# A change to a kernel

A Trainium2 kernel in Tile. Each change is traced through the code before it is run; then its result is given, and at the end why.

## The inputs

From the reference program:

~~~python
D_MODEL = 2048
BATCH = 1
SEQ = 256
DEPTH = 2
DEC_BATCH = 8
DEC_SEQ = 4
PAST_LEN = 2048
PAGE_SIZE = 128
S5_WIDTH = D_MODEL // 2
CONV_WIDTH = D_MODEL - S5_WIDTH
S5_GROUP_CH = 16
S5_GROUPS = S5_WIDTH // S5_GROUP_CH
S5_STATE = 64
IN_COLS = S5_WIDTH + 2 * CONV_WIDTH
CONV_K = 31
D_FF = (11 * D_MODEL) // 4
FFN_K = 3
PE_DIM = 256
LN_EPS = 1e-5
DT_MIN = 1e-3
DT_MAX = 1e-1
ALPHA = (2.0 * DEPTH) ** 0.25
BETA = (8.0 * DEPTH) ** -0.25
kernel_name = "hymba_s5_conformer_convffn_deepnorm_step"
~~~

The reference program's inputs, by name, type and shape:

~~~text
x_prompt: float32 [1, 256, 2048]
x_sample: float32 [8, 4, 2048]
state_s5_re: float32 [2, 8, 64, 64]
state_s5_im: float32 [2, 8, 64, 64]
cache_conv: float32 [2, 8, 30, 1024]
cache_ffn_conv: float32 [2, 8, 2, 11264]
p_prompt: float32 [2, 1, 256, 256]
p_sample: float32 [2, 8, 4, 256]
w_in: float32 [2, 2048, 3072]
s5_lam_re: float32 [2, 64, 64]
s5_lam_im: float32 [2, 64, 64]
s5_log_dt: float32 [2, 64]
s5_b_re: float32 [2, 64, 64, 16]
s5_b_im: float32 [2, 64, 64, 16]
s5_c_re: float32 [2, 64, 16, 64]
s5_c_im: float32 [2, 64, 16, 64]
s5_d: float32 [2, 64, 16]
s5_w_glu: float32 [2, 1024, 1024]
conv_w: float32 [2, 31, 1024]
conv_b: float32 [2, 1024]
conv_ln_g: float32 [2, 1024]
conv_ln_b: float32 [2, 1024]
w_out: float32 [2, 2048, 2048]
ln1_g: float32 [2, 2048]
ln1_b: float32 [2, 2048]
ffn_w_up: float32 [2, 2048, 11264]
ffn_conv_w: float32 [2, 3, 11264]
ffn_conv_b: float32 [2, 11264]
ffn_w_down: float32 [2, 5632, 2048]
ln2_g: float32 [2, 2048]
ln2_b: float32 [2, 2048]
pe_w: float32 [2, 256, 2048]
pe_w_gate: float32 [2, 2048, 2048]
ln3_g: float32 [2, 2048]
ln3_b: float32 [2, 2048]
~~~

## The kernel

This version passes the check below. Parts that the changes do not touch are left out, as marked.

~~~python
from contextlib import ExitStack
import concourse.bass as bass
import concourse.tile as tile
from concourse import mybir
from concourse.masks import make_identity
F32 = mybir.dt.float32
F32R = mybir.dt.float32r
I32 = mybir.dt.int32
AF = mybir.ActivationFunctionType
OP = mybir.AluOpType
P = 128
DM = 2048
KD = DM // P
SEQ = 256
NB = 8
NT = 4
TOK = SEQ + NB * NT
DEPTH = 2
GROUPS = 64
ST = 64
CIN = 16
NPAIR = GROUPS // 2
S5C = 8
CVC = 8
CK = 31
FF = 44
FH = (15, 15, 14)
PEK = 2
EPS = 1e-5
ALPHA = (2.0 * DEPTH) ** 0.25
CW = 30 + SEQ + 1
CS = CK - 1 + NT + 1
CBW = CW + NB * CS
STW = CBW - 3
EW = 2 + SEQ + NB * 6
TG = TOK // 3
UB = 8
SB = 8
SPLIT_AHEAD = 2
RAW_BUFS = 4
SUB_BUFS = 5
LO_BUFS = 4
S5_RATE = 2800.0
LOOK = 1
PRM = {}
# ... lines 46 to 51 left out
NPRM = _o
EPARTS = ((0, 1, 2), (3, 4, 5), (6, 7), (8, 9, 10), (11, 12, 13), (14, 15))
def _order(mat, ms, ks, g):
    ms, ks = list(ms), list(ks)
    out = [(mat, k, m) for k in ks for m in ms[:g]]
    for m in ms[g:]:
        out += [(mat, k, m) for k in ks]
    return out
def layer_phases():
    ph = [("u0", _order("w_in", range(4), range(KD), 4))]
# ... lines 62 to 86 left out
PHASES = layer_phases()
NBLK = sum(len(b) for _, b in PHASES)
NUNIT = NBLK // UB
assert NUNIT * UB == NBLK
class Core:
    def __init__(self, tc, a, ctx):
        self.tc, self.nc, self.a, self.ctx = tc, tc.nc, a, ctx
        self.bg = []
        self.lz, self.lz_n = None, 0
        self.pos = 0
        self.next_dma = 0
        self.next_hi = 0
        self.next_lo = 0
        self.raw = {}
        self.sub = {}
        self.nblk = DEPTH * NBLK
    def stream_dma(self, upto):
        upto = min(upto, self.nblk // UB - 1)
        while self.next_dma <= upto:
            u = self.next_dma
            t = self.wp.tile([P, UB * P], F32, tag="wraw", name="wraw", bufs=RAW_BUFS)
            self.nc.sync.dma_start(t, self.a["wts"][u])
            self.raw[u] = t
            self.next_dma += 1
    def stream_hi(self, upto):
        upto = min(upto, self.nblk // SB - 1)
        while self.next_hi <= upto:
            s = self.next_hi
            self.stream_dma(s + 1)
            hi = self.wp.tile([P, SB * P], F32R, tag="whi", name="whi", bufs=SUB_BUFS)
            self.nc.scalar.activation(hi, self.raw[s], AF.Copy)
            self.sub[s] = [hi]
            self.next_hi += 1
    def stream_lo(self, upto):
        upto = min(upto, self.nblk // SB - 1)
        while self.next_lo <= upto:
            s = self.next_lo
            self.stream_hi(s)
            lo = self.wp.tile([P, SB * P], F32R, tag="wlo", name="wlo", bufs=LO_BUFS)
            self.nc.vector.tensor_tensor(lo, self.raw.pop(s), self.sub[s][0].bitcast(F32), OP.subtract)
            self.sub[s].append(lo)
            self.next_lo += 1
            self.stream_dma(s + RAW_BUFS)
    def next_block(self):
        s, o = divmod(self.pos, SB)
        if o == 0:
            self.stream_hi(s + SPLIT_AHEAD + 1)
            self.stream_lo(s + SPLIT_AHEAD)
            self.sub.pop(s - 1, None)
            self.tick()
        hi, lo = self.sub[s]
        self.pos += 1
        return hi[:, o * P:(o + 1) * P], lo[:, o * P:(o + 1) * P]
    def start(self, gen, rate):
        b = [gen, rate, 0.0]
        self.bg.append(b)
        return b
    def tick(self):
        for b in list(self.bg):
            b[2] = min(b[2] + b[1], 2 * b[1])
            while b[2] > 0 and self.step(b):
                pass
    def step(self, b):
        try:
            cost = next(b[0])
        except StopIteration:
            if b in self.bg:
                self.bg.remove(b)
            return False
        if cost is None:
            return False
        b[2] -= cost
        return True
    def finish(self, b):
        while b in self.bg:
            self.step(b)
    def pipeline(self, n, stages):
        last = max(d for d, _ in stages)
        for t in range(n + last):
            for d, f in stages:
                if 0 <= t - d < n:
                    f(t - d)
            if t >= last:
                yield
    def lazy(self, gen):
        self.lz, self.lz_n = gen, 0
    def need(self, k):
        while self.lz is not None and self.lz_n <= k + LOOK:
            try:
                next(self.lz)
                self.lz_n += 1
            except StopIteration:
                self.lz = None
    def acc_tile(self):
        return self.ps.tile([P, 512], F32, tag="acc", name="acc", bufs=5)
# ... lines 182 to 184 left out
        for _, k, m in blocks:
            tot[m] = tot.get(m, 0) + 1
            seen[m] = 0
        for _, k, m in blocks:
# ... lines 189 to 200 left out
    def ln_begin(self, n):
        return {"n": n, "i": 0}
    def ln_tile(self, tag, bufs=1):
        return self.lp.tile([P, TOK], F32, tag=tag, name=tag, bufs=bufs)
    def ln_banks(self, st, n):
        if st["n"] != DM:
            return [self.acc_tile() for _ in range(n)]
        t = self.ps.tile([P, 2, 512], F32, tag="two", name="lnp", bufs=1)
        return [t[:, i] for i in range(n)]
    def ln_acc(self, st, v):
        nc = self.nc
        i = st["i"]
        if i == 0:
            cps = self.ln_banks(st, 1)[0]
            nc.tensor.matmul(cps[:, :TOK], self.ones_1, v, start=True, stop=True)
            st["c"], st["s1"], st["s2"] = self.ln_tile("ln_c"), self.ln_tile("ln_s1"), self.ln_tile("ln_s2")
            nc.scalar.activation(st["c"], cps[:, :TOK], AF.Copy, scale=1.0 / P)
        nc.vector.tensor_tensor(v, v, st["c"], OP.subtract)
        if i == 0:
            nc.scalar.activation(st["s2"], v, AF.Square)
            st["v0"] = v
        else:
            q = self.ln_tile("ln_q", 2)
            nc.scalar.activation(q, v, AF.Square)
            nc.vector.tensor_tensor(st["s1"], st["v0"] if i == 1 else st["s1"], v, OP.add)
            nc.vector.tensor_tensor(st["s2"], st["s2"], q, OP.add)
        st["i"] += 1
    def ln_finish(self, st, fill=None, keep=False):
# ... lines 229 to 231 left out
        V = nc.vector
# ... lines 233 to 240 left out
        q, h, y, t = [self.lp.tile([TG, 3], F32, tag=f"ln_n{k}", name=f"ln_n{k}", bufs=1) for k in range(4)]
        yi = self.lp.tile([TG, 3], I32, tag="ln_ni", name="ln_ni", bufs=1)
# ... lines 243 to 245 left out
        V.tensor_scalar(h, q, 0.5, None, op0=OP.mult)
        V.tensor_scalar(yi, q.bitcast(I32), 1, None, op0=OP.logical_shift_right)
        V.tensor_scalar(yi, yi, -1.0, 1597463007.0, op0=OP.mult, op1=OP.add)
        V.tensor_copy(y, yi.bitcast(F32))
        for _ in range(4):
# ... lines 251 to 254 left out
        dg = self.lp.tile([TG, 3, TG], F32, tag="ln_dg", name="ln_dg", bufs=1)
# ... lines 256 to 266 left out
    def ln_sub(self, st, v):
        nc = self.nc
        nc.vector.tensor_tensor(v, v, st["md"], OP.subtract)
    def ln_scale(self, st, v):
        t = self.ln_tile("ln_d", 2)
        self.nc.vector.tensor_tensor(t, v, st["r"], OP.mult)
        return t
    def split_hi(self, k, src, scale=1.0):
        self.nc.scalar.activation(self.xh[k], src, AF.Copy, scale=scale)
    def split_lo(self, k, src, scale=1.0):
        if scale == 1.0:
            self.nc.vector.tensor_tensor(self.xl[k], src, self.xh[k].bitcast(F32), OP.subtract)
        else:
            self.nc.vector.scalar_tensor_tensor(self.xl[k], src, scale, self.xh[k].bitcast(F32),
                                                op0=OP.mult, op1=OP.subtract)
    def split_x(self, k, src, scale=1.0):
        self.split_hi(k, src, scale)
        self.split_lo(k, src, scale)
    def xs(self, k):
        self.need(k)
        return self.xh[k], self.xl[k]
    def prm(self, name, i):
        if name in ("ln3_g", "ln3_b"):
            return self.ln3[:, self.layer, int(name == "ln3_b"), i:i + 1]
        o = PRM[name] + i
        return self.par[:, o:o + 1]
    def ln_layer(self, st, which, fill=None):
        nc = self.nc
        self.ln_finish(st, fill)
        gb = [(self.prm(f"ln{which}_g", m), self.prm(f"ln{which}_b", m)) for m in range(KD)]
        def norm(m):
            t = self.ln_scale(st, self.x32[m])
            g, b = gb[m]
            nc.scalar.activation(self.xh[m], t, AF.Identity, bias=b, scale=g)
            nc.scalar.activation(self.x32[m], t, AF.Identity, bias=b, scale=g)
        def low(m):
            nc.vector.tensor_tensor(self.xl[m], self.x32[m], self.xh[m].bitcast(F32), OP.subtract)
        self.lazy(self.pipeline(KD, ((0, lambda m: self.ln_sub(st, self.x32[m])), (1, norm), (3, low))))
    def setup(self, mp):
        nc, a = self.nc, self.a
        C = DEPTH * NPAIR
        V = nc.vector
        slots = []
        def slot():
            n = len(slots)
            t = mp.tile([P, 2 * TOK], F32, tag="sA" if n % 2 else "sB", name="su", bufs=5)
            slots.append(t)
            return t
        cur = [None, 9]
        def tl(w=C):
            k = -(-w // C)
            if cur[1] + k > 9:
                cur[0], cur[1] = slot(), 0
            o = cur[1] * C
            cur[1] += k
            return cur[0][:, o:o + w]
        par = tl(3 * C)
        nc.sync.dma_start(par, a["s5par"])
        lr, li, ld = par[:, 0:C], par[:, C:2 * C], par[:, 2 * C:3 * C]
        dt, x1, th, em1, s1 = tl(), tl(), tl(), tl(), tl()
        MG = 12582912.0
        def exp_parts(x, y, n, r, acc, si):
            V.tensor_scalar(y, x, -87.0, 88.0, op0=OP.max, op1=OP.min)
            V.tensor_scalar(n, y, 1.4426950408889634, MG, op0=OP.mult, op1=OP.add)
            V.tensor_scalar(n, n, -MG, None, op0=OP.add)
            V.scalar_tensor_tensor(r, n, -0.693145751953125, y, op0=OP.mult, op1=OP.add)
            V.scalar_tensor_tensor(r, n, -1.4286068203094172e-06, r, op0=OP.mult, op1=OP.add)
            V.tensor_scalar(acc, r, 1.0 / 40320.0, None, op0=OP.mult)
            for f in (5040.0, 720.0, 120.0, 24.0, 6.0, 2.0, 1.0):
                V.scalar_tensor_tensor(acc, acc, 1.0 / f, r, op0=OP.add, op1=OP.mult)
            V.tensor_scalar(si.bitcast(I32), n, 127.0, 8388608.0, op0=OP.add, op1=OP.mult)
            return acc, si
        w = [tl() for _ in range(5)]
        p, s = exp_parts(ld, *w)
        V.scalar_tensor_tensor(dt, p, 1.0, s, op0=OP.add, op1=OP.mult)
        V.tensor_tensor(x1, lr, dt, OP.mult)
        V.tensor_tensor(th, li, dt, OP.mult)
        yield 2000.0
        C1 = 0.159149169921875
        C2 = 0.15915494309189535 - C1
        thl, t1, t2, f = tl(), tl(), tl(), tl()
        thr = mp.tile([P, C], F32R, tag="yw", name="thr", bufs=1)
        V.tensor_copy(thr, th)
        thh = thr.bitcast(F32)
        V.tensor_tensor(thl, th, thh, OP.subtract)
        V.tensor_scalar(t1, thh, C1, None, op0=OP.mult)
        V.tensor_scalar(t2, t1, MG, -MG, op0=OP.add, op1=OP.add)
        V.tensor_tensor(t1, t1, t2, OP.subtract)
        V.tensor_scalar(t2, thh, C2, None, op0=OP.mult)
        V.scalar_tensor_tensor(t2, thl, 0.15915494309189535, t2, op0=OP.mult, op1=OP.add)
        V.tensor_tensor(f, t1, t2, OP.add)
        V.tensor_scalar(t2, f, MG, -MG, op0=OP.add, op1=OP.add)
        V.tensor_tensor(f, f, t2, OP.subtract)
        V.tensor_scalar(f, f, 0.49999997, -0.5, op0=OP.min, op1=OP.max)
        V.tensor_scalar(t1, f, 4294967296.0, None, op0=OP.mult)
        V.tensor_copy(self.fint, t1)
        yield 1700.0
        p, s = exp_parts(x1, *w)
        V.scalar_tensor_tensor(self.mag, p, 1.0, s, op0=OP.add, op1=OP.mult)
        V.tensor_tensor(em1, p, s, OP.mult)
        V.tensor_scalar(s1, s, -1.0, None, op0=OP.add)
        V.tensor_tensor(em1, em1, s1, OP.add)
        yield 2000.0
        sn, sh, cm, cs = tl(), tl(), tl(), tl()
        nc.scalar.activation(sn, f, AF.Sin, scale=6.283185307179586)
        nc.scalar.activation(sh, f, AF.Sin, scale=3.141592653589793)
        V.scalar_tensor_tensor(cm, sh, -2.0, sh, op0=OP.mult, op1=OP.mult)
        V.tensor_scalar(cs, cm, 1.0, None, op0=OP.add)
        V.tensor_tensor(self.abr, self.mag, cs, OP.mult)
        V.tensor_tensor(self.abi, self.mag, sn, OP.mult)
        nr, den, qr, qi = tl(), tl(), tl(), tl()
        V.tensor_tensor(nr, em1, cs, OP.mult)
        V.tensor_tensor(nr, nr, cm, OP.add)
# ... lines 380 to 387 left out
        V.tensor_tensor(qi, self.abi, lr, OP.mult)
        V.tensor_tensor(t1, nr, li, OP.mult)
        V.tensor_tensor(qi, qi, t1, OP.subtract)
        V.tensor_tensor(qi, qi, den, OP.mult)
        yield 2500.0
        tp = self.ps.tile([P, 512], F32, tag="one", name="tp", bufs=1)
        qt = mp.tile([C, 2, P], F32, tag="y5", name="qt", bufs=1)
        for i, q in enumerate((qr, qi)):
            nc.tensor.transpose(tp[:C, i * P:(i + 1) * P], q, self.ident)
        V.tensor_copy(qt, tp[:C, :2 * P].rearrange("p (i x) -> p i x", i=2))
        for i in range(2):
            nc.sync.dma_start(self.q_d[i], qt[:, i])
        mask2 = tl(2)
        nc.sync.dma_start(mask2, a["mask2"])
        assert len(slots) <= 5
        HC = S5C // 2
        W = HC * ST
        for l in range(DEPTH):
            for z in range(2):
                bt, qb, bb, w1 = slot(), slot(), slot(), slot()
                bt = bt[:, :2 * W].rearrange("p (i x) -> p i x", i=2)
                qb = qb[:, :2 * W].rearrange("p (i c s) -> p i c s", i=2, c=HC)
                bb = bb[:, :2 * W].rearrange("p (i x) -> p i x", i=2)
                w1 = w1[:, :W]
                nc.sync.dma_start(bt, a["s5b"][l][:, :, z * W:(z + 1) * W])
                for i in range(2):
                    src = self.q_d[i].rearrange("(l c x) y -> l c (x y)", l=DEPTH, c=S5C)[l]
                    src = src.rearrange("c (g p) -> g c p", g=8)[:, z * HC:(z + 1) * HC]
                    for g in range(8):
                        nc.sync.dma_start(qb[CIN * g:CIN * g + CIN, i],
                                          src[g:g + 1].to_broadcast([CIN, HC, ST]))
                qf = qb.rearrange("p i c s -> p i (c s)")
                V.tensor_tensor(bb[:, 0], qf[:, 0], bt[:, 0], OP.mult)
                V.tensor_tensor(w1, qf[:, 1], bt[:, 1], OP.mult)
                V.tensor_tensor(bb[:, 0], bb[:, 0], w1, OP.subtract)
                V.tensor_tensor(bb[:, 1], qf[:, 0], bt[:, 1], OP.mult)
                V.tensor_tensor(w1, qf[:, 1], bt[:, 0], OP.mult)
                V.tensor_tensor(bb[:, 1], bb[:, 1], w1, OP.add)
                yield 2000.0
                for gs in range(2):
                    bm = slot()[:, :2 * W].rearrange("p (c i s) -> p c i s", c=HC, i=2)
                    for i in range(2):
                        V.tensor_scalar(bm[:, :, i], bb[:, i].rearrange("p (c s) -> p c s", c=HC),
                                        mask2[:, gs:gs + 1], None, op0=OP.mult)
                    for i in range(2):
                        o = (2 * i + gs) * ST
                        nc.sync.dma_start(self.bm_d[l, z * HC:(z + 1) * HC, :, o:o + ST].rearrange("c p x -> p c x"),
                                          bm[:, :, i])
                yield 800.0
    def tables(self, l):
        nc = self.nc
        for i in range(NPAIR):
            col = l * NPAIR + i
            ph = self.tp.tile([P, TOK], I32, tag="ph", name="ph", bufs=1)
            pc = self.tp.tile([P, TOK], I32, tag="pc", name="pc", bufs=1)
            tb = self.tp.tile([P, 2, TOK], F32, tag="tb", name="tb", bufs=1)
            nc.gpsimd.tensor_tensor(ph, self.tix, self.fint[:, col:col + 1].to_broadcast([P, TOK]), OP.mult)
            nc.gpsimd.tensor_tensor(pc, ph, self.quart.to_broadcast([P, TOK]), OP.add)
            sc = 6.283185307179586 / 4294967296.0
            nc.scalar.activation(tb[:, 1], ph, AF.Sin, scale=sc)
            nc.scalar.activation(tb[:, 0], pc, AF.Sin, scale=sc)
            nc.sync.dma_start(self.tab_d[l, i], tb.rearrange("p a t -> p (a t)"))
            self.tabn[l] = i + 1
            yield 1400.0
    def s5(self, l, mp):
        nc, a = self.nc, self.a
        V, G = nc.vector, nc.gpsimd
        if l == 0:
            yield from self.setup(mp)
        tabs = self.tables(l)
        def tab_upto(i):
            while self.tabn[l] <= min(i, NPAIR - 1):
                next(tabs)
        tab_upto(1)
        fin = mp.tile([P, NPAIR, 2, 9], F32, name="fin", tag="fin")
        h0 = mp.tile([P, NPAIR, 2, NB], F32, name="h0", tag="stb", bufs=2)
        ah = fin[:, :, :, 0:NB]
        hw = mp.tile([P, NPAIR, NB], F32, name="hw", tag="y5")
        nc.sync.dma_start(h0, a["h0"][l])
        sl = slice(l * NPAIR, (l + 1) * NPAIR)
        shp = [P, NPAIR, NB]
        ar = self.abr[:, sl].rearrange("p (c o) -> p c o", o=1).to_broadcast(shp)
        ai = self.abi[:, sl].rearrange("p (c o) -> p c o", o=1).to_broadcast(shp)
        G.tensor_tensor(ah[:, :, 0], h0[:, :, 0], ar, OP.mult)
        G.tensor_tensor(hw, h0[:, :, 1], ai, OP.mult)
        G.tensor_tensor(ah[:, :, 0], ah[:, :, 0], hw, OP.subtract)
        G.tensor_tensor(ah[:, :, 1], h0[:, :, 1], ar, OP.mult)
        G.tensor_tensor(hw, h0[:, :, 0], ai, OP.mult)
        G.tensor_tensor(ah[:, :, 1], ah[:, :, 1], hw, OP.add)
        loads, bus = {}, {}
        def load(i):
            if i >= NPAIR:
                return
            c, q = divmod(i, 4)
            tab_upto(i + 3)
            tb = mp.tile([P, 2, TOK], F32, tag="stb", name="stb", bufs=2)
            nc.sync.dma_start(tb.rearrange("p a t -> p (a t)"), self.tab_d[l, i])
            nc.sync.dma_start(self.bpad[q][32 * q:32 * q + 32], self.bm_d[l, c, 32 * q:32 * q + 32])
            loads[i] = tb
        def decay(i):
            d0 = mp.tile([P, 2 * TOK], F32, tag="sd0", name="sd0", bufs=1)
            col = l * NPAIR + i
            nc.scalar.activation(d0.rearrange("p (r t) -> p r t", r=2),
                                 self.mask01.to_broadcast([P, 2, TOK]), AF.Copy, scale=self.mag[:, col:col + 1])
            return d0
        def inject(i):
            c, q = divmod(i, 4)
            bu = self.ps.tile([P, 2, 512], F32, tag="two", name="bu", bufs=1)
            for r in range(2):
                nc.tensor.matmul(bu[:, r, :TOK], self.bpad[q][:, r * P:(r + 1) * P], self.u32[c],
                                 start=True, stop=True)
            return bu
        def out_mat(c):
            ct = mp.tile([P, 3, P], F32, tag="sct", name="sct", bufs=1)
            nc.sync.dma_start(ct[:, 0:2], a["s5c"][l, c])
            nc.scalar.activation(ct[:, 2], ct[:, 0], AF.Copy, scale=-1.0)
            nc.scalar.activation(ct[:, 1], ct[:, 1], AF.Copy, scale=-1.0)
            return ct
        def project(c, ct, hs):
            y = self.ps.tile([P, 512], F32, tag="one", name="y", bufs=1)
            for j, (w, s, r) in enumerate(((0, 1, 0), (1, 1, 1), (1, 0, 0), (2, 0, 1))):
                for z in range(4):
                    nc.tensor.matmul(y[32 * z:32 * z + 32, :TOK], ct[:, w, 32 * z:32 * z + 32],
                                     hs[z][s][:, r], start=(j == 0), stop=(j == 3),
                                     tile_position=(0, 32 * z))
            return y
        def gelu(c, y):
            u = self.u32[c]
            y5 = mp.tile([P, TOK], F32, tag="y5", name="y5", bufs=1)
            w = mp.tile([P, TOK], F32, tag="yw", name="yw", bufs=1)
            V.scalar_tensor_tensor(y5, u, self.prm("s5_d", c), y[:, :TOK], op0=OP.mult, op1=OP.add)
            nc.scalar.activation(w, y5, AF.Square)
            V.tensor_scalar(w, w, 0.044715, 1.0, op0=OP.mult, op1=OP.add)
            V.tensor_tensor(w, w, y5, OP.mult)
            nc.scalar.activation(w, w, AF.Tanh, scale=0.7978845608028654)
            V.scalar_tensor_tensor(u, w, 1.0, y5, op0=OP.add, op1=OP.mult)
            self.gdone.append(c)
        def last(t):
            return t[:, SEQ - 1:TOK:NT]
        load(0)
        load(1)
        d0 = decay(0)
        while 0 not in self.u_ready:
            yield None
        bu = inject(0)
        yield 100.0
        hs, prev = [], None
        for i in range(NPAIR):
            c, q = divmod(i, 4)
            tb = loads.pop(i)
            if q == 0:
                ct = out_mat(c) if prev is None else None
            shp = [P, 2, TOK]
            cosb = tb[:, 0:1].to_broadcast(shp)
            sinb = tb[:, 1:2].to_broadcast(shp)
            A = mp.tile(shp, F32, tag="sA", name="sA", bufs=5)
            B = mp.tile(shp, F32, tag="sB", name="sB", bufs=5)
            V.tensor_tensor(A, bu[:, :, :TOK], cosb, OP.mult)
            V.tensor_tensor(B, bu[:, :, :TOK], sinb, OP.mult)
            V.tensor_tensor(A[:, 0], A[:, 0], B[:, 1], OP.add)
            V.tensor_tensor(A[:, 1], A[:, 1], B[:, 0], OP.subtract)
            first = A[:, :, SEQ:TOK].rearrange("p r (b t) -> p r b t", t=NT)[:, :, :, 0]
            V.tensor_tensor(first, first, ah[:, i], OP.add)
            if i + 1 < NPAIR:
                while (i + 1) // 4 not in self.u_ready:
                    yield None
                bu = inject(i + 1)
            yield 2200.0
            if prev is not None:
                y = project(*prev)
                ct = out_mat(c)
            Af = A.rearrange("p r t -> p (r t)")
            V.tensor_tensor_scan(Af, d0, Af, 0.0, OP.mult, OP.add)
            if i + 1 < NPAIR:
                d0 = decay(i + 1)
            V.tensor_tensor(B, A, cosb, OP.mult)
            V.tensor_tensor(A, A, sinb, OP.mult)
            load(i + 2)
            G.tensor_tensor(fin[:, i, 0], last(B[:, 0]), last(A[:, 1]), OP.subtract)
            G.tensor_tensor(fin[:, i, 1], last(A[:, 0]), last(B[:, 1]), OP.add)
            hs.append((A, B))
            yield 2050.0
            if prev is not None:
                gelu(prev[0], y)
                prev = None
                yield 1400.0
            if q == 3:
                prev, hs = (c, ct, hs), []
        gelu(prev[0], project(*prev))
        nc.sync.dma_start(a["fin"][l], fin)
    def mixer(self, l, ph):
        nc, a = self.nc, self.a
        V = nc.vector
        with self.tc.tile_pool(name="mx", bufs=1) as mp:
            self.u32 = [mp.tile([P, TOK], F32, name=f"u32_{c}", tag=f"u32_{c}") for c in range(S5C)]
            cvo = [mp.tile([P, TOK], F32, name=f"cvo_{c}", tag=f"cvo_{c}") for c in range(CVC)]
            self.u_ready, self.gdone = set(), []
            scan = self.start(self.s5(l, mp), S5_RATE)
            def ev_u(m, acc):
                nc.scalar.activation(self.u32[m], acc, AF.Copy)
                self.u_ready.add(m)
            self.run(ph["u0"], self.xs, ev_u)
            cst = self.ln_begin(CVC * P)
            stacks, cbuf = {}, {}
            def stack(j):
                cb = cbuf.pop(j)
                out = []
                for b in range(4):
                    t = mp.tile([P, STW], F32, tag="stack", name="stack", bufs=4)
                    for s in range(4):
                        nc.sync.dma_start(t[32 * s:32 * s + 32], cb[32 * b:32 * b + 32, s:s + STW])
                    out.append(t)
                nc.sync.dma_start(a["convo"][l, j], cb)
                cw = mp.tile([P, 4, 8, 32], F32, tag="cw", name="cw", bufs=1)
                nc.sync.dma_start(cw, a["convw"][l, j])
                stacks[j] = (out, cw)
            def window(t, off):
                w = t[:, off:off + (NB - 1) * CS + NT]
                return bass.AP(tensor=w.tensor, offset=w.offset, ap=[list(w.ap[0]), [CS, NB], [1, NT]])
            def conv(j):
                st, cw = stacks.pop(j)
                o = self.ps.tile([P, 512], F32, tag="one", name="cvps", bufs=1)
                for k in range(8):
                    for b in range(4):
                        nc.tensor.matmul(o[32 * b:32 * b + 32, :SEQ], cw[:, b, k], st[b][:, 4 * k:4 * k + SEQ],
                                         start=(k == 0), stop=False, tile_position=(0, 32 * b))
                    for b in range(4):
                        nc.tensor.matmul(o[32 * b:32 * b + 32, SEQ:TOK], cw[:, b, k], window(st[b], CW + 4 * k),
                                         start=False, stop=(k == 7), tile_position=(0, 32 * b))
                nc.scalar.activation(cvo[j], o[:, :TOK], AF.Identity, bias=self.prm("conv_b", j))
                self.ln_acc(cst, cvo[j])
            for j in range(CVC):
                cb = mp.tile([P, CBW], F32, tag="cbuf", name="cbuf", bufs=1)
                nc.sync.dma_start(cb, a["convi"][l, j])
                cbuf[j] = cb
                part = {}
                def ev(m, acc):
                    t = mp.tile([P, TOK], F32, tag="cvt", name="cvt", bufs=3)
                    if m < 16:
                        nc.scalar.activation(t, acc, AF.Copy, scale=0.5)
# ... lines 628 to 630 left out
                    v = part["v"]
                    V.scalar_tensor_tensor(cb[:, 30:30 + SEQ], t[:, :SEQ], 1.0, v[:, :SEQ],
                                           op0=OP.add, op1=OP.mult)
                    new = cb[:, CW:].rearrange("p (b t) -> p b t", t=CS)[:, :, CK - 1:CK - 1 + NT]
                    V.scalar_tensor_tensor(new, t[:, SEQ:].rearrange("p (b t) -> p b t", t=NT), 1.0,
                                           v[:, SEQ:].rearrange("p (b t) -> p b t", t=NT),
                                           op0=OP.add, op1=OP.mult)
                self.run(ph[f"p{j}"], self.xs, ev)
                if j:
                    conv(j - 1)
                stack(j)
                if j == 4:
                    self.run(ph["u1"], self.xs, ev_u)
            self.run(ph["u2"], self.xs, ev_u)
            conv(CVC - 1)
            self.run(ph["u3"], self.xs, ev_u)
            self.ln_finish(cst, keep=True)
            th = {}
            def c_norm(j):
                t = self.ln_scale(cst, cvo[j])
                nc.scalar.activation(cvo[j], t, AF.Identity, bias=self.prm("conv_ln_b", j),
                                     scale=self.prm("conv_ln_g", j))
                nc.scalar.activation(t, cvo[j], AF.Tanh, scale=0.5)
                th[j] = t
            def c_silu(j):
                V.scalar_tensor_tensor(cvo[j], th.pop(j), 1.0, cvo[j], op0=OP.add, op1=OP.mult)
                self.split_hi(j, cvo[j], 0.5)
            self.lazy(self.pipeline(CVC, ((0, lambda j: self.ln_sub(cst, cvo[j])), (1, c_norm), (2, c_silu),
                                          (3, lambda j: self.split_lo(j, cvo[j], 0.5)))))
            def ev_oc(m, acc):
                V.scalar_tensor_tensor(self.x32[m], self.x32[m], ALPHA, acc, op0=OP.mult, op1=OP.add)
                if m >= 4:
                    while self.gdone:
                        c = self.gdone.pop(0)
                        self.split_x(8 + c, self.u32[c])
# ... lines 666 to 670 left out
            def ev_g(m, acc):
                t = mp.tile([P, TOK], F32, tag="cvt", name="gt", bufs=3)
                nc.scalar.activation(t, acc, AF.Tanh, scale=0.25)
                V.scalar_tensor_tensor(t, t, 1.0, self.u32[m], op0=OP.add, op1=OP.mult)
                self.split_x(m, t, 0.25)
# ... lines 676 to 678 left out
            def ev_os(m, acc):
                V.tensor_tensor(self.x32[m], self.x32[m], acc, OP.add)
                self.ln_acc(st, self.x32[m])
            self.run(ph["os"], self.xs, ev_os)
        return st
    def load_p(self, l):
        nc = self.nc
        p32 = self.tp.tile([P, PEK, TOK], F32, name="p32", tag="tb", bufs=1)
        nc.sync.dma_start(p32, self.a["pt"][l])
        nc.scalar.activation(self.phi, p32, AF.Copy)
        nc.vector.tensor_tensor(self.plo, p32, self.phi.bitcast(F32), OP.subtract)
    def embed_part(self, ph, z, e):
        self.run(ph[f"e{z}"], lambda k: (self.phi[:, k], self.plo[:, k]),
                 lambda m, acc: self.nc.scalar.activation(e[m % 8], acc, AF.Copy, scale=0.5))
    def ffn(self, l, ph, st, e8):
        nc, a = self.nc, self.a
        V = nc.vector
        with self.tc.tile_pool(name="ff", bufs=1) as fp:
            NH = 2 * max(FH)
            ring = [fp.tile([P, EW], F32, name=f"fe{i}", tag=f"fe{i}") for i in range(3)]
# ... lines 699 to 701 left out
            hh = [fp.tile([P, TOK], F32R, name=f"hh{i}", tag=f"hh{i}") for i in range(nh)]
            hl = [fp.tile([P, TOK], F32R, name=f"hl{i}", tag=f"hl{i}") for i in range(nh)]
            tabs = self.start(self.tables(l + 1), 300.0) if l + 1 < DEPTH else None
            cnt = [0]
            half = {}
            def samp(t, o, n):
                return t[:, o:o + NB * 6].rearrange("p (b x) -> p b x", x=6)[:, :, :n]
            def ev_up(m, acc):
                e = ring[cnt[0] % 3]
                cnt[0] += 1
                j = m % FF
                z = 2 * (j - j0) + m // FF
                es = e[:, 2 + SEQ:].rearrange("p (b x) -> p b x", x=6)
                nc.gpsimd.tensor_copy(es[:, :, 0:2], cache[:, z])
                nc.scalar.activation(e[:, 2:2 + SEQ], acc[:, :SEQ], AF.Copy)
                nc.scalar.activation(es[:, :, 2:6], acc[:, SEQ:].rearrange("p (b t) -> p b t", t=NT), AF.Copy)
                o = fp.tile([P, EW], F32, tag="fo", name="fo", bufs=3)
                w = EW - 2
# ... lines 720 to 723 left out
                V.scalar_tensor_tensor(o[:, :w], e[:, 0:EW - 2], self.prm("ffn_conv_w0", m), o[:, :w],
                                       op0=OP.mult, op1=OP.add)
                nc.gpsimd.tensor_copy(stage[:, z, :, 0], e[:, SEQ:EW:6])
                nc.gpsimd.tensor_copy(stage[:, z, :, 1], e[:, SEQ + 1:EW:6])
                if m < FF:
                    half[j] = o
                    return
                g = half.pop(j)
                th = fp.tile([P, EW], F32, tag="fth", name="fth", bufs=3)
                nc.scalar.activation(th[:, :w], g[:, :w], AF.Tanh, scale=0.5)
                V.scalar_tensor_tensor(g[:, :w], th[:, :w], 1.0, g[:, :w], op0=OP.add, op1=OP.mult)
                h = th[:, :TOK]
                V.tensor_tensor(h[:, :SEQ], g[:, :SEQ], o[:, :SEQ], OP.mult)
                V.tensor_tensor(h[:, SEQ:].rearrange("p (b t) -> p b t", t=NT),
                                self.samp4(g), self.samp4(o), OP.mult)
                i = j - j0
                nc.scalar.activation(hh[i], h, AF.Copy, scale=0.5)
                V.scalar_tensor_tensor(hl[i], h, 0.5, hh[i].bitcast(F32), op0=OP.mult, op1=OP.subtract)
            self.ln_layer(st, 1, lambda z: self.embed_part(ph, z, e8))
            st = self.ln_begin(DM)
            def ev_d0(m, acc):
                V.scalar_tensor_tensor(self.x32[m], self.x32[m], ALPHA, acc, op0=OP.mult, op1=OP.add)
            def ev_dn(m, acc):
                V.tensor_tensor(self.x32[m], self.x32[m], acc, OP.add)
                if last:
                    self.ln_acc(st, self.x32[m])
            j0 = 0
            for h, n in enumerate(FH):
                last = h == len(FH) - 1
                cache = fp.tile([P, NH, NB, 2], F32, name="fcache", tag="fcache")
                nc.sync.dma_start(cache[:, :2 * n], a["ffni"][l][:, j0:j0 + n].rearrange("p j g b t -> p (j g) b t"))
                stage = fp.tile([P, NH, 9, 2], F32, name="fstage", tag="fstage")
                self.run(ph[f"up{h}"], self.xs, ev_up)
                nc.sync.dma_start(a["ffno"][l][:, j0:j0 + n].rearrange("p j g b t -> p (j g) b t"), stage[:, :2 * n])
                self.run(ph[f"dn{h}"], lambda k: (hh[k - j0], hl[k - j0]), ev_d0 if h == 0 else ev_dn)
                j0 += n
# ... lines 760 to 762 left out
    def samp4(self, t):
        w = t[:, SEQ + 2:SEQ + 2 + (NB - 1) * 6 + NT]
        return bass.AP(tensor=w.tensor, offset=w.offset, ap=[list(w.ap[0]), [6, NB], [1, NT]])
    def embed(self, l, ph, st, e8):
        nc, a = self.nc, self.a
        V = nc.vector
        with self.tc.tile_pool(name="pg", bufs=1) as ep:
            e = e8 + [ep.tile([P, TOK], F32, name=f"e{m}", tag=f"e{m}") for m in range(8, KD)]
            self.ln_layer(st, 2, lambda z: self.embed_part(ph, 3 + z, e[8:]))
            st3 = self.ln_begin(DM)
            def ev(m, acc):
                t = ep.tile([P, TOK], F32, tag="et", name="et", bufs=2)
                nc.scalar.activation(t, acc, AF.Tanh, scale=0.5)
                V.scalar_tensor_tensor(t, t, 1.0, e[m], op0=OP.add, op1=OP.mult)
                V.scalar_tensor_tensor(self.x32[m], self.x32[m], ALPHA, t, op0=OP.mult, op1=OP.add)
                self.ln_acc(st3, self.x32[m])
# ... lines 779 to 783 left out
        def out(m):
            t = self.ln_scale(st3, self.x32[m])
            nc.scalar.activation(self.x32[m], t, AF.Identity, bias=self.prm("ln3_b", m), scale=self.prm("ln3_g", m))
            nc.sync.dma_start(a["y"][m], self.x32[m])
        for _ in self.pipeline(KD, ((0, lambda m: self.ln_sub(st3, self.x32[m])), (1, out))):
            pass
    def build(self):
        nc, tc, a = self.nc, self.tc, self.a
        ctx = self.ctx
        self.pp = ctx.enter_context(tc.tile_pool(name="pp", bufs=1))
        self.wp = ctx.enter_context(tc.tile_pool(name="wp", bufs=1))
        self.lp = ctx.enter_context(tc.tile_pool(name="lp", bufs=1))
        self.tp = ctx.enter_context(tc.tile_pool(name="tp", bufs=1))
        self.ps = ctx.enter_context(tc.tile_pool(name="ps", bufs=1, space=bass.MemoryType.PSUM))
        self.dp = ctx.enter_context(tc.tile_pool(name="dp", bufs=1, space=bass.MemoryType.DRAM))
        pp = self.pp
        self.x32 = [pp.tile([P, TOK], F32, name=f"x32_{k}") for k in range(KD)]
        self.xh = [pp.tile([P, TOK], F32R, name=f"xh_{k}") for k in range(KD)]
        self.xl = [pp.tile([P, TOK], F32R, name=f"xl_{k}") for k in range(KD)]
        self.ones_v = pp.tile([P, P], F32, name="ones_v")
        self.ones_d = pp.tile([P, P], F32, name="ones_d")
        self.ones_1 = pp.tile([P, P], F32, name="ones_1")
        self.ident = pp.tile([P, P], F32, name="ident")
        self.quart = pp.tile([P, 1], I32, name="quart")
        self.tix = pp.tile([P, TOK], I32, name="tix")
        self.mask01 = pp.tile([P, 1, TOK], F32, name="mask01")
        self.bpad = [pp.tile([P, 256], F32, name=f"bpad{q}") for q in range(4)]
        for k in range(0, 4):
            nc.sync.dma_start(self.x32[k], a["xt"][k])
        self.stream_dma(0)
        for k in range(4, KD):
            nc.sync.dma_start(self.x32[k], a["xt"][k])
        nc.vector.memset(self.ones_v, 1.0 / (CVC * P))
        nc.vector.memset(self.ones_d, 1.0 / DM)
        nc.vector.memset(self.ones_1, 1.0)
        make_identity(nc, self.ident)
        nc.gpsimd.memset(self.quart, 1 << 30)
        nc.gpsimd.iota(self.tix[:, :SEQ], pattern=[[1, SEQ]], base=0, channel_multiplier=0)
        nc.gpsimd.iota(self.tix[:, SEQ:], pattern=[[0, NB], [1, NT]], base=0, channel_multiplier=0)
        nc.gpsimd.memset(self.mask01, 1.0)
        nc.gpsimd.memset(self.mask01[:, 0, 0:1], 0.0)
        nc.gpsimd.memset(self.mask01[:, 0, SEQ:TOK:NT], 0.0)
        for q in range(4):
            nc.gpsimd.memset(self.bpad[q], 0.0)
        self.lazy(self.pipeline(KD, ((0, lambda k: self.split_hi(k, self.x32[k])),
                                     (1, lambda k: self.split_lo(k, self.x32[k])))))
        self.ln3 = pp.tile([P, DEPTH, 2, KD], F32, name="ln3")
        nc.sync.dma_start(self.ln3, a["ln3"])
        self.tabn = [0] * DEPTH
        C = DEPTH * NPAIR
        self.mag = pp.tile([P, C], F32, name="mag")
        self.abr = pp.tile([P, C], F32, name="abr")
        self.abi = pp.tile([P, C], F32, name="abi")
        self.fint = pp.tile([P, C], I32, name="fint")
        self.phi = pp.tile([P, PEK, TOK], F32R, name="phi")
        self.plo = pp.tile([P, PEK, TOK], F32R, name="plo")
        self.bm_d = self.dp.tile([DEPTH, S5C, P, 256], F32, name="bm_d")
        self.tab_d = self.dp.tile([DEPTH, NPAIR, P, 2 * TOK], F32, name="tab_d")
        self.q_d = self.dp.tile([2, C, P], F32, name="q_d")
        ph = dict(PHASES)
        for l in range(DEPTH):
            self.layer = l
            self.par = pp.tile([P, NPRM], F32, name="par", tag="par", bufs=1)
            nc.sync.dma_start(self.par, a["prm"][l])
            st = self.mixer(l, ph)
            with tc.tile_pool(name="e8", bufs=1) as ep:
                e8 = [ep.tile([P, TOK], F32, name=f"e{m}", tag=f"e{m}") for m in range(8)]
# ... lines 851 to 853 left out
def hybrid_kernel(tc, a):
    with tc.manual_schedule(), ExitStack() as ctx:
        Core(tc, a, ctx).build()
def _pack(inp):
    import numpy as np
    f = {k: np.asarray(v, dtype=np.float32) for k, v in inp.items()}
    o = {}
    wts = np.empty((DEPTH, NUNIT, P, UB, P), np.float32)
    seq = [b for _, bl in PHASES for b in bl]
    for mat in sorted({b[0] for b in seq}):
        idx = np.array([i for i, b in enumerate(seq) if b[0] == mat])
        ks = np.array([seq[i][1] for i in idx])
        ms = np.array([seq[i][2] for i in idx])
        for l in range(DEPTH):
            w = f[mat][l]
# ... lines 869 to 871 left out
    def feat(xp, xs):
        x = np.concatenate([xp.reshape(SEQ, -1), xs.reshape(NB * NT, -1)], 0)
        return np.ascontiguousarray(x.T)
    o["xt"] = feat(f["x_prompt"], f["x_sample"]).reshape(KD, P, TOK)
    o["pt"] = np.stack([feat(f["p_prompt"][l], f["p_sample"][l]).reshape(PEK, P, TOK).transpose(1, 0, 2)
                        for l in range(DEPTH)])
    prm = np.zeros((DEPTH, P, NPRM), np.float32)
    for l in range(DEPTH):
        def put(name, v):
            v = v.reshape(-1, P).T
            prm[l, :, PRM[name]:PRM[name] + v.shape[1]] = v
        for n in ("ln1_g", "ln1_b", "ln2_g", "ln2_b", "conv_b", "conv_ln_g", "conv_ln_b",
                  "ffn_conv_b", "s5_d"):
            put(n, f[n][l])
        for t in range(3):
            put(f"ffn_conv_w{t}", f["ffn_conv_w"][l, t])
    o["prm"] = prm
    o["ln3"] = np.stack([f[n].reshape(DEPTH, KD, P) for n in ("ln3_g", "ln3_b")], 1).transpose(3, 0, 1, 2)
    def st(v):
        return v.reshape(DEPTH, NPAIR, 2, ST).transpose(2, 3, 0, 1).reshape(P, DEPTH * NPAIR)
    ld = np.broadcast_to(f["s5_log_dt"][..., None], (DEPTH, GROUPS, ST))
    o["s5par"] = np.stack([st(f["s5_lam_re"]), st(f["s5_lam_im"]), st(ld)], 1)
    o["s5b"] = np.stack([f[n].reshape(DEPTH, S5C, 8, ST, CIN).transpose(0, 2, 4, 1, 3).reshape(DEPTH, P, S5C * ST)
                         for n in ("s5_b_re", "s5_b_im")], 2)
    c = np.zeros((DEPTH, S5C, 2, ST, 2, 4, 2, CIN), np.float32)
    for i, n in enumerate(("s5_c_re", "s5_c_im")):
        v = f[n].reshape(DEPTH, S5C, 4, 2, CIN, ST)
        for gs in range(2):
            c[:, :, gs, :, i, :, gs, :] = v[:, :, :, gs].transpose(0, 1, 4, 2, 3)
    o["s5c"] = c.reshape(DEPTH, S5C, P, 2, P)
    o["h0"] = np.stack([f[n].reshape(DEPTH, NB, NPAIR, 2, ST).transpose(0, 3, 4, 2, 1).reshape(DEPTH, P, NPAIR, NB)
                        for n in ("state_s5_re", "state_s5_im")], 3)
    cw = np.zeros((DEPTH, CVC, 4, 32, 4, 8, 32), np.float32)
    w = np.zeros((DEPTH, 32, CVC * P), np.float32)
    w[:, :CK] = f["conv_w"]
    w = w.reshape(DEPTH, 8, 4, CVC, 4, 32).transpose(0, 3, 2, 5, 4, 1)
    for i in range(32):
        cw[:, :, :, i, :, :, i] = w[:, :, :, i]
    o["convw"] = cw.reshape(DEPTH, CVC, P, 4, 8, 32)
    cv = np.zeros((DEPTH, CVC, P, CBW), np.float32)
    cc = f["cache_conv"].reshape(DEPTH, NB, CK - 1, CVC, P).transpose(0, 3, 4, 1, 2)
    for b in range(NB):
        cv[..., CW + b * CS:CW + b * CS + CK - 1] = cc[:, :, :, b]
    o["convi"] = cv
    o["ffni"] = f["cache_ffn_conv"].reshape(DEPTH, NB, 2, 2, FF, P).transpose(0, 5, 4, 3, 1, 2)
    m2 = np.zeros((P, 2), np.float32)
    for g in range(8):
        m2[g * CIN:(g + 1) * CIN, g % 2] = 1.0
    o["mask2"] = m2
    return {k: np.ascontiguousarray(v) for k, v in o.items()}
OUTS = {
    "y": (KD, P, TOK),
    "fin": (DEPTH, P, NPAIR, 2, 9),
    "convo": (DEPTH, CVC, P, CBW),
    "ffno": (DEPTH, P, FF, 2, 9, 2),
}
def _unpack(r):
    import numpy as np
    y = r["y"].reshape(DM, TOK)
    yp = np.ascontiguousarray(y[:, :SEQ].T).reshape(1, SEQ, DM)
    ys = np.ascontiguousarray(y[:, SEQ:].T).reshape(NB, NT, DM)
    fin = r["fin"].reshape(DEPTH, 2, ST, NPAIR, 2, 9).transpose(4, 0, 5, 3, 1, 2)
    fin = np.ascontiguousarray(fin).reshape(2, DEPTH, 9, GROUPS, ST)
    co = r["convo"]
    cp = np.ascontiguousarray(co[..., SEQ:SEQ + CK - 1].transpose(0, 3, 1, 2)).reshape(DEPTH, 1, CK - 1, CVC * P)
    cs = co[..., CW:].reshape(DEPTH, CVC, P, NB, CS)[..., NT:NT + CK - 1]
    cs = np.ascontiguousarray(cs.transpose(0, 3, 4, 1, 2)).reshape(DEPTH, NB, CK - 1, CVC * P)
    ff = np.ascontiguousarray(r["ffno"].transpose(0, 4, 5, 3, 2, 1)).reshape(DEPTH, 9, 2, 2 * FF * P)
    return (yp, ys, fin[0][:, :1], fin[1][:, :1], cp, ff[:, :1],
            fin[0][:, 1:], fin[1][:, 1:], cs, ff[:, 1:])
def kernel(**inputs):
# ... lines 943 to 947 left out
    for name, v in packed.items():
        arrays[f"in_{name}_dram"] = v
        a[name] = nc.dram_tensor(f"in_{name}_dram", v.shape, F32, kind="ExternalInput").ap()
    for i, (name, shape) in enumerate(OUTS.items()):
        a[name] = nc.dram_tensor(f"out_{i}_dram", shape, F32, kind="ExternalOutput").ap()
# ... lines 953 to 957 left out
~~~

## The check

Each version is built for the chip and then run in the instruction-level simulator with its race detector on. The run must end, and the outputs must be finite and agree with the reference within bounds. A version can fail by a data race, a semaphore race, a deadlock, NaN or inf, wrong values, a read of memory that it has not written, or a refusal by the build. The simulator fills memory that was never written with NaN and refuses most reads of bytes that still belong to an earlier tile. Tile gives a tile its slot at its first write; tiles of one tag take their slots in the order in which the code first writes them, while other ready work may be reordered; a deadlock over slots is found when the kernel is built.

## Change 1, to the kernel above

~~~diff
--- before.py
+++ after.py
@@ -397,43 +397,37 @@
         V.tensor_copy(qt, tp[:C, :2 * P].rearrange("p (i x) -> p i x", i=2))
         for i in range(2):
             nc.sync.dma_start(self.q_d[i], qt[:, i])
-        mask2 = tl(2)
-        nc.sync.dma_start(mask2, a["mask2"])
         assert len(slots) <= 5
-        HC = S5C // 2
-        W = HC * ST
+        W = S5C * ST
+        qg = mp.tile([8, 2, DEPTH, S5C, ST], F32, tag="stack", name="qg", bufs=1)
+        for i in range(2):
+            src = self.q_d[i].rearrange("(x y) z -> x (y z)", y=4)
+            nc.sync.dma_start(qg[:, i].rearrange("g l c p -> g (l c) p"), src.rearrange("x (g p) -> g x p", g=8))
         for l in range(DEPTH):
-            for z in range(2):
-                bt, qb, bb, w1 = slot(), slot(), slot(), slot()
-                bt = bt[:, :2 * W].rearrange("p (i x) -> p i x", i=2)
-                qb = qb[:, :2 * W].rearrange("p (i c s) -> p i c s", i=2, c=HC)
-                bb = bb[:, :2 * W].rearrange("p (i x) -> p i x", i=2)
-                w1 = w1[:, :W]
-                nc.sync.dma_start(bt, a["s5b"][l][:, :, z * W:(z + 1) * W])
-                for i in range(2):
-                    src = self.q_d[i].rearrange("(l c x) y -> l c (x y)", l=DEPTH, c=S5C)[l]
-                    src = src.rearrange("c (g p) -> g c p", g=8)[:, z * HC:(z + 1) * HC]
-                    for g in range(8):
-                        nc.sync.dma_start(qb[CIN * g:CIN * g + CIN, i],
-                                          src[g:g + 1].to_broadcast([CIN, HC, ST]))
-                qf = qb.rearrange("p i c s -> p i (c s)")
-                V.tensor_tensor(bb[:, 0], qf[:, 0], bt[:, 0], OP.mult)
-                V.tensor_tensor(w1, qf[:, 1], bt[:, 1], OP.mult)
-                V.tensor_tensor(bb[:, 0], bb[:, 0], w1, OP.subtract)
-                V.tensor_tensor(bb[:, 1], qf[:, 0], bt[:, 1], OP.mult)
-                V.tensor_tensor(w1, qf[:, 1], bt[:, 0], OP.mult)
-                V.tensor_tensor(bb[:, 1], bb[:, 1], w1, OP.add)
-                yield 2000.0
+            bt = [slot()[:, :W] for _ in range(2)]
+            qbt = self.ps.tile([P, 2, 512], F32, tag="two", name="qb", bufs=1)
+            qb = [qbt[:, i] for i in range(2)]
+            for i in range(2):
+                nc.sync.dma_start(bt[i], a["s5b"][l, i])
+                nc.tensor.matmul(qb[i], self.repl, qg[:, i, l].rearrange("g c p -> g (c p)"), start=True, stop=True)
+            bb = [slot()[:, :W] for _ in range(2)]
+            w1 = slot()[:, :W]
+            V.tensor_tensor(bb[0], qb[0], bt[0], OP.mult)
+            V.tensor_tensor(w1, qb[1], bt[1], OP.mult)
+            V.tensor_tensor(bb[0], bb[0], w1, OP.subtract)
+            yield 1800.0
+            V.tensor_tensor(bb[1], qb[0], bt[1], OP.mult)
+            V.tensor_tensor(w1, qb[1], bt[0], OP.mult)
+            V.tensor_tensor(bb[1], bb[1], w1, OP.add)
+            yield 1800.0
+            for i in range(2):
                 for gs in range(2):
-                    bm = slot()[:, :2 * W].rearrange("p (c i s) -> p c i s", c=HC, i=2)
-                    for i in range(2):
-                        V.tensor_scalar(bm[:, :, i], bb[:, i].rearrange("p (c s) -> p c s", c=HC),
-                                        mask2[:, gs:gs + 1], None, op0=OP.mult)
-                    for i in range(2):
-                        o = (2 * i + gs) * ST
-                        nc.sync.dma_start(self.bm_d[l, z * HC:(z + 1) * HC, :, o:o + ST].rearrange("c p x -> p c x"),
-                                          bm[:, :, i])
-                yield 800.0
+                    bm = slot()[:, :W]
+                    V.tensor_scalar(bm, bb[i], self.mask2[:, gs:gs + 1], None, op0=OP.mult)
+                    o = (2 * i + gs) * ST
+                    nc.sync.dma_start(self.bm_d[l, :, :, o:o + ST].rearrange("c p x -> p c x"),
+                                      bm.rearrange("p (c s) -> p c s", c=S5C))
+            yield 1400.0
     def tables(self, l):
         nc = self.nc
         for i in range(NPAIR):
@@ -500,9 +494,10 @@
         def out_mat(c):
             ct = mp.tile([P, 3, P], F32, tag="sct", name="sct", bufs=1)
             nc.sync.dma_start(ct[:, 0:2], a["s5c"][l, c])
+            return ct
+        def out_neg(ct):
             nc.scalar.activation(ct[:, 2], ct[:, 0], AF.Copy, scale=-1.0)
             nc.scalar.activation(ct[:, 1], ct[:, 1], AF.Copy, scale=-1.0)
-            return ct
         def project(c, ct, hs):
             y = self.ps.tile([P, 512], F32, tag="one", name="y", bufs=1)
             for j, (w, s, r) in enumerate(((0, 1, 0), (1, 1, 1), (1, 0, 0), (2, 0, 1))):
@@ -572,6 +567,7 @@
                 prev = None
                 yield 1400.0
             if q == 3:
+                out_neg(ct)
                 prev, hs = (c, ct, hs), []
         gelu(prev[0], project(*prev))
         nc.sync.dma_start(a["fin"][l], fin)
@@ -591,28 +587,27 @@
             stacks, cbuf = {}, {}
             def stack(j):
                 cb = cbuf.pop(j)
-                out = []
-                for b in range(4):
-                    t = mp.tile([P, STW], F32, tag="stack", name="stack", bufs=4)
-                    for s in range(4):
-                        nc.sync.dma_start(t[32 * s:32 * s + 32], cb[32 * b:32 * b + 32, s:s + STW])
-                    out.append(t)
+                d = self.dp.tile([P, CBW], F32, tag="cb_d", name="cb_d", bufs=2)
+                nc.sync.dma_start(d, cb)
+                out = mp.tile([P, 4, STW], F32, tag="stack", name="stack", bufs=1)
+                for s in range(4):
+                    nc.sync.dma_start(out[32 * s:32 * s + 32], d[:, s:s + STW].rearrange("(b c) w -> c b w", b=4))
                 nc.sync.dma_start(a["convo"][l, j], cb)
                 cw = mp.tile([P, 4, 8, 32], F32, tag="cw", name="cw", bufs=1)
                 nc.sync.dma_start(cw, a["convw"][l, j])
                 stacks[j] = (out, cw)
-            def window(t, off):
-                w = t[:, off:off + (NB - 1) * CS + NT]
+            def window(t, b, off):
+                w = t[:, b, off:off + (NB - 1) * CS + NT]
                 return bass.AP(tensor=w.tensor, offset=w.offset, ap=[list(w.ap[0]), [CS, NB], [1, NT]])
             def conv(j):
                 st, cw = stacks.pop(j)
                 o = self.ps.tile([P, 512], F32, tag="one", name="cvps", bufs=1)
                 for k in range(8):
                     for b in range(4):
-                        nc.tensor.matmul(o[32 * b:32 * b + 32, :SEQ], cw[:, b, k], st[b][:, 4 * k:4 * k + SEQ],
+                        nc.tensor.matmul(o[32 * b:32 * b + 32, :SEQ], cw[:, b, k], st[:, b, 4 * k:4 * k + SEQ],
                                          start=(k == 0), stop=False, tile_position=(0, 32 * b))
                     for b in range(4):
-                        nc.tensor.matmul(o[32 * b:32 * b + 32, SEQ:TOK], cw[:, b, k], window(st[b], CW + 4 * k),
+                        nc.tensor.matmul(o[32 * b:32 * b + 32, SEQ:TOK], cw[:, b, k], window(st, b, CW + 4 * k),
                                          start=False, stop=(k == 7), tile_position=(0, 32 * b))
                 nc.scalar.activation(cvo[j], o[:, :TOK], AF.Identity, bias=self.prm("conv_b", j))
                 self.ln_acc(cst, cvo[j])
@@ -829,6 +824,10 @@
                                      (1, lambda k: self.split_lo(k, self.x32[k])))))
         self.ln3 = pp.tile([P, DEPTH, 2, KD], F32, name="ln3")
         nc.sync.dma_start(self.ln3, a["ln3"])
+        self.mask2 = pp.tile([P, 2], F32, name="mask2")
+        self.repl = pp.tile([8, P], F32, name="repl")
+        nc.sync.dma_start(self.mask2, a["mask2"])
+        nc.sync.dma_start(self.repl, a["repl"])
         self.tabn = [0] * DEPTH
         C = DEPTH * NPAIR
         self.mag = pp.tile([P, C], F32, name="mag")
@@ -892,7 +891,7 @@
     ld = np.broadcast_to(f["s5_log_dt"][..., None], (DEPTH, GROUPS, ST))
     o["s5par"] = np.stack([st(f["s5_lam_re"]), st(f["s5_lam_im"]), st(ld)], 1)
     o["s5b"] = np.stack([f[n].reshape(DEPTH, S5C, 8, ST, CIN).transpose(0, 2, 4, 1, 3).reshape(DEPTH, P, S5C * ST)
-                         for n in ("s5_b_re", "s5_b_im")], 2)
+                         for n in ("s5_b_re", "s5_b_im")], 1)
     c = np.zeros((DEPTH, S5C, 2, ST, 2, 4, 2, CIN), np.float32)
     for i, n in enumerate(("s5_c_re", "s5_c_im")):
         v = f[n].reshape(DEPTH, S5C, 4, 2, CIN, ST)
@@ -918,6 +917,10 @@
     for g in range(8):
         m2[g * CIN:(g + 1) * CIN, g % 2] = 1.0
     o["mask2"] = m2
+    rp = np.zeros((8, P), np.float32)
+    for g in range(8):
+        rp[g, g * CIN:(g + 1) * CIN] = 1.0
+    o["repl"] = rp
     return {k: np.ascontiguousarray(v) for k, v in o.items()}
 OUTS = {
     "y": (KD, P, TOK),
~~~

### Trace

1. The diff, in order.
 - `setup`: the local `mask2` goes. `qg` is [8,2,2,8,64], tag "stack". It adds `qbt` in PSUM tag "two", `repl` matmuls, slots of W=512 columns, and whole-width `bm` stores to `bm_d`.
 - `out_mat` loses its two negations. `out_neg(ct)` does them at q == 3.
 - `stack(j)` goes through a DRAM tile `cb_d` (two buffers) and one SBUF tile [P,4,STW], tag "stack", bufs=1. `window` and `conv` index b inside it.
 - `build` loads `self.mask2` and `self.repl`. `_pack` stacks `s5b` on axis 1 and adds `repl`.

2. Who writes the new names? `o["repl"]` is [8,128] with ones at `rp[g, g*16:(g+1)*16]`. The loop over `packed` makes `a["repl"]`. Both DMAs are issued in `build` before `mixer`, which starts `setup`. `np.stack(..., 1)` of (2,128,512) arrays gives (2,2,128,512), so `a["s5b"][l, i]` is [128,512], matching `bt[i]`. The only printed reader of `s5b` is the changed one.

3. Does `qg` hold the right elements? `q_d[i]` is [64,128], row = l*32 + pair. "(x y) z -> x (y z)" with y=4 gives 16 rows of 512, x = l*8+c. "x (g p) -> g x p" gives [8,16,64]. The destination `qg[:, i]` viewed as g (l c) p is also [8,16,64]. The old code read c (g p) with the same split, so group g of chunk c lands on partition g. The matmul takes K=8, M=128, N=512. Row 16g+r of the output is qg[g], as the eight broadcasts gave. The last `q_d` store precedes the read in code on a tile the framework tracks, so its completion is awaited.

4. Are the PSUM operands legal? `qbt` is [P,2,512] F32, so each `qbt[:, i]` is one 2 KiB bank and N=512 just fits. Each group is a single matmul with start=True. The Trainium skill's PSUM page permits VectorE at most one tensor input from PSUM. `V.tensor_tensor(bb[0], qb[0], bt[0])` has one; so do the other three products, and the add and subtract take SBUF only. Tags acc 5 + one 1 + two 2 is 8 banks, as before.

5. Can "stack" with one buffer lock up? If `stack(0)` were written in code between the writing of `qg` and its l=1 matmul, the slot wait could close a cycle. The ticks: `u0` has 4*16=64 blocks, so eight ticks at rate 2800. Tick 1: 2800-2000-1700 = -900. Tick 2: 1900-2000 = -100. Tick 3: 2700-2500=200, then the section with `qg` and the l=0 matmuls, -1600. Tick 4: 1200-1800 = -600. Tick 5: 2200-1400=800, then l=1's matmuls, -1000. All readers of `qg` are emitted by tick 5 of `u0`, before `p0` and `stack(0)`. Layer 1 has no `setup` and a new pool. No cycle exists.

6. Tag "two": `qbt` for l=0 is last read before the second 1800 yield; l=1's follows, then `bu` from `inject(0)`. The convolution norm has n=1024, so `ln_banks` gives it "acc" tiles. No foreign allocation falls between a write and a later read of `qbt`.

7. Slots. The printed `tl` calls fill slots 0 to 2 (hidden lines 380-387 may use more), and the assert still caps them at five. Taking three, l=0 uses n=3,4 for bt, 5,6 bb, 7 w1, 8-11 bm. On sA: 1,3,5,7,9, then 11 reuses 1, whose reads are already emitted. On l=1: 12,13 bt, 14,15 bb, 16 w1, 17-20 bm. First writes are bb0, w1, bb1; no tile waits for a reader emitted after it. Width 512 fits in 576.

8. `bm` values: for i, gs the store goes to o=(2i+gs)*64, as [128,8,64] on both sides. (0,0) gives 0, (0,1) 64, (1,1) 192. `inject` reads columns r*128 onward, real then imaginary, matching.

9. `out_neg`: at i=0 `ct=out_mat(0)`; at i=3 `out_neg` fills plane 2 and negates plane 1; then `prev` takes it. At i=4 `ct` is None for a moment, `project(*prev)` runs, then `ct=out_mat(1)` waits for the sct slot. At i=7 `out_neg` acts on that. At i=31 it precedes the final `project`. Each tile is negated once, plane 2 is written before matmul w=2 reads it.

10. `stack`: CW=287, CS=35, CBW=567, STW=564. `d[:, s:s+564]` ends at 567 for s=3. "(b c) w -> c b w" with b=4 is [32,4,564], and out[32s+c,b,x]=cb[32b+c,s+x] equals the old layout. DMA queue order does not give write-then-read through DRAM, as the skill's DMA page says; the tracked tile `d` supplies the completion wait. `cb` is wholly loaded and updated before the copy.

11. `conv(j-1)` comes before `stack(j)`, so one buffer has its readers emitted first; `conv(7)` follows `u2`. `window` at k=7: off=287+28=315, plus 7*35+4=249, ends at 564 exactly. `w.offset` carries b, and the partition step comes from `w.ap[0]`, so dim 0 is one row.

12. Space in the mixer, rounding to 32 bytes. pp before: 71488. wp: 13*4096=53248. lp printed: 9376. tp: 4608. mx: 73440 with the old stack at 4*2272. Sum 212160, against about 212,800. New: mask2 +32, repl +512, stack 9024 instead of 9088, so 212640. This leaves about 200 bytes by the printed tiles. `ln_finish` has hidden lines that may hold small tiles, so the total cannot be closed; the printed lines show it fitting.

13. Weighing. The layout and ordering questions each close. The riskiest new access is the shared one-buffer "stack" slot between `qg` and `stack(0)`; the tick budget closes it, since l=1's `nc.tensor.matmul(qb[i], self.repl, ...)` is emitted in tick 5 of `u0`. The remaining doubt is the 480-byte growth near the SBUF limit. The forecast is a pass.

Verdict before the run: it passes the check (chance of passing: 84 in 100).

### Result

The version passed the check.

## Why change 1 passed

A near version deadlocked:

~~~text
DeadlockException: Deadlock detected!
Tile ph_590 (needed by I-593, InstTensorTensor from kernel.py::437) is waiting for a slot of tag 'ph' (without tag= or offset=, a tile's tag is its name) of pool 'tp' (bufs=1); all of that tag's slots are held by ph_582.
Tile whi_467 (needed by I-468, InstActivation from kernel.py::117) is waiting for a slot of tag 'whi' (without tag= or offset=, a tile's tag is its name) of pool 'wp' (bufs=5); all of that tag's slots are held by whi_214, whi_218, whi_299, whi_351, whi_430.
[cut]
~~~

From that version to this one:

~~~diff
--- before.py
+++ after.py
@@ -406,5 +406,6 @@
         for l in range(DEPTH):
             bt = [slot()[:, :W] for _ in range(2)]
-            qb = [self.acc_tile() for _ in range(2)]
+            qbt = self.ps.tile([P, 2, 512], F32, tag="two", name="qb", bufs=1)
+            qb = [qbt[:, i] for i in range(2)]
             for i in range(2):
                 nc.sync.dma_start(bt[i], a["s5b"][l, i])
~~~

The easiest break was the PSUM slot of the `self.repl` product. `setup` is stepped by `tick()` inside `next_block`, in the middle of `u0`. `_order("w_in", range(4), range(KD), 4)` runs k outermost over four m. When tick 3 emits the first `repl` matmuls, after 16 blocks (k=0 to 3), four accumulators are already open.

The near version took `qb` from `acc_tile()`, tag "acc" with `bufs=5`. Four open sums and two `qb` tiles need six. The second `qb` matmul then waits for a slot that only the evacuation of a `u0` sum frees. That sum's remaining matmuls come later in program order, and `tc.manual_schedule()` in `hybrid_kernel` holds TensorE to that order.

The message names `whi_467`, with five `whi` tiles held, and `ph_590`, but in its printed part no "acc" tile. Both fit a stopped TensorE, with ScalarE then stuck at the weight copy. That chain is likely, because the body of `run` is left out.

This version writes `qbt`, tag "two", `bufs=1`: two banks that the `u0` sums never take. Its earlier readers are VectorE products emitted before the next `qbt`, and `inject(0)` comes after both. The deciding rule, slots counted against tiles open at once, comes from the code and the message.

On a chip. No chip run of this version is shown, and a pass in the simulator leaves that open.

The trace in hindsight. The forecast was right. Steps 4 and 6 decided it: the bank count of 5+1+2, and the check that tag "two" has no foreign allocation between a `qbt` write and its reads. Step 5's budgets recount correctly, with l=1's matmuls in tick 5. No step worked out that four open sums leave one "acc" slot.

Step 12 is false in "pp before: 71488". The `put` names give 448 parameter columns, and the printed tiles then give 71456, so the new total is 212608 and about 200 bytes are left. That step also rested on left-out lines of `ln_finish`; the pass settles that the kernel fits. Step 7 rested on lines it called hidden, and the pass settles that `assert len(slots) <= 5` holds.

To carry over. When a background generator that is stepped inside a running matmul phase gains a PSUM tile, count the accumulators that phase already holds open under the same tag, at the tick where the new matmul is emitted.
